# A change to a kernel

A Trainium2 kernel in Tile. Each change is traced through the code before it is run; then its result is given, and at the end why.

## The inputs

From the reference program:

~~~python
D_MODEL = 1024
BATCH = 1
SEQ = 256
DEPTH = 2
GRID_W = 64
CTX_LEN = 256
HEAD_DIM = 64
MIX_WIDTH = D_MODEL
A_HEADS = MIX_WIDTH // (2 * HEAD_DIM)
A_WIDTH = A_HEADS * HEAD_DIM
DECAY_LORA = 64
ICLR_LORA = 64
GATE_LORA = 128
B_HEADS = MIX_WIDTH // (2 * HEAD_DIM)
B_KV_HEADS = 2
WINDOW = 128
BLOCK = 128
C_HEADS = MIX_WIDTH // (2 * HEAD_DIM)
NA_KH = 8
NA_KW = 16
NA_QC = 16
NA_KC = 32
D_HEADS = MIX_WIDTH // (2 * HEAD_DIM)
D_KV_HEADS = 2
D_FF = 4 * D_MODEL
ROPE_BASE = 10000.0
NORM_EPS = 1e-6
GN_EPS = 64e-5
NEG_INF = -1e30
ATTN_SCALE = HEAD_DIM ** -0.5
N_EVEN = (DEPTH + 1) // 2
N_ODD = DEPTH // 2
A_IN = 3 * A_WIDTH + 2 * DECAY_LORA + 2 * ICLR_LORA + GATE_LORA
B_IN = (B_HEADS + 2 * B_KV_HEADS) * HEAD_DIM
C_IN = 3 * C_HEADS * HEAD_DIM
D_IN = (D_HEADS + 2 * D_KV_HEADS) * HEAD_DIM
EVEN_IN = A_IN + B_IN
ODD_IN = C_IN + D_IN
DEPTH_2 = 1
NSA_HEADS = 8
NSA_KV_GROUPS = 2
NSA_GROUP = NSA_HEADS // NSA_KV_GROUPS
NSA_HEAD_DIM = 64
ROPE_THETA = 500000.0
def setup_inputs(seed=0):
    out = dict(first_inputs(seed))
    for name, value in second_inputs(seed + 1).items():
        if name != "x":
            out[name + "_2"] = value
    return out
def setup_inputs(seed=0):
    import zlib
    import numpy as np
    out = dict(_drawn_inputs(seed))
    spreads = {}
    factors = {'a_w2': 8.0,
     'a_a0': 4.377,
     'a_gn_w': 3.195,
     'a_gn_b': 6.48,
     'b_sink': 8.0,
     'd_q_gain': 8.0,
     'd_k_gain': 8.0,
     'norm_mix_w_2': 4.207,
     'cmp_pe_k_2': 64.0,
     'cmp_pe_v_2': 64.0,
     'ret_gn_w_2': 8.0,
     'norm_ffn_w_2': 13.117,
     'ffn_conv_b_2': 26.881,
     'norm_final_w_2': 7.788,
     'c_rpb': 3.006}
    for name, (base, spread) in spreads.items():
        noise = np.random.default_rng([zlib.crc32(name.encode()), seed]).standard_normal(out[name].shape)
        drawn = base * np.exp(spread * noise) if base else spread * noise
        out[name] = jnp.asarray(drawn.astype(out[name].dtype))
    for name, factor in factors.items():
        out[name] = (out[name] * factor).astype(out[name].dtype)
    return out
~~~

## The kernel

This version passes the check below. Parts that the changes do not touch are left out, as marked.

~~~python
import math
from contextlib import ExitStack
import numpy as np
import concourse.bass as bass
import concourse.tile as tile
from concourse import mybir
from concourse._compat import with_exitstack
F32 = mybir.dt.float32
F32R = mybir.dt.float32r
AF = mybir.ActivationFunctionType
OP = mybir.AluOpType
AX = mybir.AxisListType
# ... lines 13 to 49 left out
    on = (d < 16)[:, None]
# ... lines 51 to 102 left out
_COFF, _CSIZE = {}, {}
# ... lines 104 to 123 left out
def body(ctx: ExitStack, tc: tile.TileContext, A, out, dbg=None):
    nc = tc.nc
    V, S, G, T = nc.vector, nc.scalar, nc.gpsimd, nc.tensor
    R = lambda ap: ap.bitcast(F32)
    cp = ctx.enter_context(tc.tile_pool(name="cp", bufs=1))
    sm = ctx.enter_context(tc.tile_pool(name="sm", bufs=4))
    psp = ctx.enter_context(tc.tile_pool(name="psp", bufs=1, space=PSUM))
# ... lines 131 to 137 left out
    B_D = ring(0, 1)
    B_S, B_P, B_O = ring(2, 3, 4), ring(5, 6), ring(7)
    B_N, B_A = ring(6, 7), ring(7)
# ... lines 141 to 145 left out
    def load_const(g, pool):
        t_ = pool.tile([128, _CSIZE[g]], F32, name="cst_" + g)
# ... lines 148 to 155 left out
    def vec(n, i=0, k=None):
        o, w = _PV[n]
        return pv[:, o + i:o + (w if k is None else i + k)]
# ... lines 159 to 162 left out
        G.tensor_scalar(r, x, scale, eps, op0=OP.mult, op1=OP.add)
# ... lines 164 to 167 left out
    def wraw(W, r0, kt, c0, n, name="raw"):
        t_ = hl[0].tile([128, 1024], F32, name=name, tag="raw", bufs=hl[1])
        v_ = t_[:, :kt * n].rearrange("p (k c) -> p k c", k=kt)
# ... lines 171 to 173 left out
        raw, _ = wraw(W, r0, kt, c0, n)
        hi = hl[0].tile([128, 1024], F32R, name="whi", tag="whi")
# ... lines 176 to 189 left out
        T.matmul(p_, wh, xh, start=first, stop=False)
        T.matmul(p_, wh, xl, start=False, stop=False)
        T.matmul(p_, wl, xh, start=False, stop=last)
    def mmX(p_, xh, xl, wh, wl, first, last):
        T.matmul(p_, xh, wh, start=first, stop=False)
        T.matmul(p_, xh, wl, start=False, stop=False)
        T.matmul(p_, xl, wh, start=False, stop=last)
    def gemm_T(W, cols, xh, xl, evac, halves=0, toks=(0, 512), kt=8):
# ... lines 198 to 200 left out
        while i < len(cols):
# ... lines 202 to 208 left out
            pts = [(B_H if grp < halves else B_D)("psT") for _ in take]
# ... lines 210 to 225 left out
        V.tensor_tensor(dst_l, src, R(dst_h), op=OP.subtract)
# ... lines 227 to 231 left out
        S.activation(th, vec(n), AF.Tanh, scale=0.5)
        t2 = sm.tile([128, 8], F32, name="sth2", tag="sth2", bufs=1)
        V.scalar_tensor_tensor(t2, th, 1.0, vec(n), op0=OP.add, op1=OP.mult)
        V.tensor_scalar(sT[:, :, i], t2, 0.5, None, op0=OP.mult)
    def ada_chunk(l, j, pool=None, bank=None):
        p_ = (bank or B_A)("psA")
# ... lines 238 to 250 left out
        q_ = (bank or B_A)("psA2")
# ... lines 252 to 259 left out
    def gain_vec(gname, l, part, who, name, o=0, n=8):
        t_ = cp.tile([128, n], F32, name=name)
        V.scalar_tensor_tensor(t_, adaT[l][:, 8 * part + o:8 * part + o + n, who], 1.0, vec(gname, 8 * l + o, n),
                               op0=OP.add, op1=OP.mult)
        return t_
    def bcast_rows(pool, tvec, name, tag, scale=1.0):
        o = pool.tile([128, 1024], F32, name=name, tag=tag)
        for h in range(2):
            p_ = B_N("psB")
# ... lines 269 to 271 left out
            S.activation(o[:, h * 512:(h + 1) * 512], p_, AF.Copy, scale=scale)
        return o
    def gain_rows(pool, gname, l, part, who, name, tag):
        t_ = sm.tile([128, 8], F32, name="gt_" + name, tag="gt", bufs=2)
        V.scalar_tensor_tensor(t_, adaT[l][:, 8 * part:8 * part + 8, who], 1.0, vec(gname, 8 * l, 8), op0=OP.add,
                               op1=OP.mult)
        return bcast_rows(pool, t_, "gr_" + name, tag)
    def gate_rows(pool, l, part, gname, who, name, tag):
        t_ = sm.tile([128, 8], F32, name="gt_" + name, tag="gt", bufs=2)
        V.tensor_tensor(t_, adaT[l][:, 8 * part:8 * part + 8, who], vec(gname, 8 * l, 8), op=OP.mult)
        return bcast_rows(pool, t_, "gr_" + name, tag, 32.0)
    def shift_rows(l, part, who, name):
        t_ = sm.tile([128, 8], F32, name="st_" + name, tag="gt", bufs=2)
        V.tensor_copy(t_, adaT[l][:, 8 * part:8 * part + 8, who])
        p_ = B_N("psSh")
        T.transpose(p_[0:8, 0:128], t_, ident)
# ... lines 288 to 290 left out
    def rstd_of(pieces, name):
        ss = sm.tile([128, 2], F32, name="ss" + name, tag="ss")
        for i, ap in enumerate(pieces):
# ... lines 294 to 300 left out
    HS = (slice(0, 512), slice(512, 1024))
    def diag_of(r, name):
        d = sm.tile([128, 128], F32, name="dg" + name, tag="dg", bufs=2)
        V.tensor_scalar(d, ident, r, 32.0, op0=OP.mult, op1=OP.mult)
        return d
    def norm_T(pool, h, grow, s8, uh, ul, name):
# ... lines 307 to 311 left out
        for half in range(2):
            p_ = B_N("psN")
            if s8 is not None:
                for j in range(4):
                    f = 4 * half + j
                    T.matmul(p_[:, j * 128:(j + 1) * 128], s8, ident[0:8, f:f + 1].to_broadcast([8, 128]),
                             start=j == 0, stop=False, skip_group_check=True)
            for j in range(4):
                f = 4 * half + j
                T.matmul(p_[:, j * 128:(j + 1) * 128], gx[:, f * 128:(f + 1) * 128], d, start=s8 is None, stop=True,
                         skip_group_check=True)
            fs = slice(4 * half, 4 * half + 4)
            split(uh[:, fs, :], ul[:, fs, :], p_.rearrange("p (f t) -> p f t", f=4))
    def post_norm_add(pool, h, o_parts, grow, name):
        r = rstd_of(o_parts, name)
        t_ = pool.tile([128, 1024], F32, name="pn" + name, tag="xn")
        for x, ap in zip(HS, o_parts):
            V.tensor_tensor(t_[:, x], ap, grow[:, x], op=OP.mult)
        for x in HS:
            V.scalar_tensor_tensor(h[:, x], t_[:, x], r, h[:, x], op0=OP.mult, op1=OP.add)
    opened = []
    def opool(name, bufs=1, side=None):
# ... lines 334 to 349 left out
    def hsrc(i):
        src = A["ctx"] if i < 2 else A["x"]
        return src[0, (i % 2) * 128:(i % 2) * 128 + 128, :]
    tok = lambda i: slice(i * 128, (i + 1) * 128)
    xT = un.tile([128, 8, 512], F32, name="xT", tag="xT", bufs=1)
    for i in range(4):
# ... lines 356 to 358 left out
        for half in range(2):
            p_ = B_6("psN")
            for j in range(4):
                f = 4 * half + j
                T.matmul(p_[:, j * 128:(j + 1) * 128], h_[:, f * 128:(f + 1) * 128], d, start=True, stop=True)
            o_ = xT[:, 4 * half:4 * half + 4, tok(i)]
            pv_ = p_.rearrange("p (f t) -> p f t", f=4)
            if half:
                V.tensor_copy(o_, pv_)
            else:
                S.activation(o_, pv_, AF.Copy)
    uh = up.tile([128, 8, 512], F32R, name="uh", tag="uh")
    ul = up.tile([128, 8, 512], F32R, name="ul", tag="ul")
    def modulated(kh):
        gs = {w: gain_vec("g_pre_mix", 0, 1, w, f"gs0{w}{kh}", 4 * kh, 4) for w in (LAT, CTX)}
        for j in range(4):
            f = 4 * kh + j
            u_ = un.tile([128, 512], F32, name="u_", tag="u_")
            for w in (CTX, LAT):
                c_ = slice(256 * (1 - w), 256 * (1 - w) + 256)
                if (j + w) % 2:
                    S.activation(u_[:, c_], xT[:, f, c_], AF.Identity, scale=gs[w][:, j:j + 1],
                                 bias=adaT[0][:, f, w:w + 1])
# ... lines 382 to 384 left out
            S.activation(uh[:, f, :], u_, AF.Copy)
            (G if j == 1 else V).tensor_tensor(ul[:, f, :], u_, R(uh[:, f, :]), op=OP.subtract)
    c0m = cp.tile([128, 15], F32, name="c0m")
    V.tensor_tensor(c0m, vec("a_mu_prev"), vec("a_mu_next"), op=OP.add)
# ... lines 389 to 398 left out
    def evac_a(j, p_):
        d_ = pT_of(j)
        S.activation(d_, p_, AF.Identity, scale=c0m[:, j:j + 1])
        V.scalar_tensor_tensor(s3(d_)[:, :, 1:256], s3(p_)[:, :, 0:255], vec("a_mu_prev", j, 1), s3(d_)[:, :, 1:256],
                               op0=OP.mult, op1=OP.add)
        V.scalar_tensor_tensor(s3(d_)[:, :, 0:255], s3(p_)[:, :, 1:256], vec("a_mu_next", j, 1), s3(d_)[:, :, 0:255],
                               op0=OP.mult, op1=OP.add)
        if j == 12:
            S.activation(d_, d_, AF.Tanh)
# ... lines 408 to 441 stand in the diff
    ada_chunk(0, 0, un)
    ada_chunk(0, 2, un)
    for kh in range(2):
        modulated(kh)
# ... lines 446 to 449 left out
        for pr, (c0, tags) in enumerate(groups):
            wh, wl = ws[pr] if pr < 2 else wchunk(W_in, kh * 512, 4, c0, 256)
            for x in range(2):
                if kh == 0:
                    pts[pr, x] = B_6("psT")
                for k in range(4):
                    mmW(pts[pr, x], wh[:, k, x * 128:(x + 1) * 128], wl[:, k, x * 128:(x + 1) * 128],
                        uh[:, 4 * kh + k, :], ul[:, 4 * kh + k, :], kh + k == 0, kh == 1 and k == 3)
# ... lines 458 to 470 stand in the diff
            hs = heads[2 * pr:2 * pr + 2]
            pts, nm = [], sm.tile([128, 2], F32, name="nm", tag="nm")
# ... lines 473 to 480 stand in the diff
                if bias is not None:
                    for ap, o, n in bias(hd):
                        V.tensor_tensor(p_[:, o:o + n], p_[:, o:o + n], ap, op=OP.add)
                V.tensor_reduce(nm[:, x:x + 1], p_[:, :nk], axis=AX.X, op=OP.max, negate=True)
            if rq is not None:
                V.tensor_tensor(nm, nm, rq(hs), op=OP.mult)
            if sink is not None:
                V.tensor_tensor(nm, nm, sink(hs), op=OP.min)
            sums = sm.tile([128, 2], F32, name="sums", tag="sums")
            P = pool.tile([128, 2, nk], F32, name="P", tag="P", bufs=2)
            for x, hd in enumerate(hs):
                sc = 1.0 if rq is None else rq(hs)[:, x:x + 1]
                S.activation(P[:, x, :], pts[x][:, :nk], AF.Exp, bias=nm[:, x:x + 1], scale=sc,
                             accum_out=sums[:, x:x + 1])
            if sink is not None:
                es = sm.tile([128, 2], F32, name="es", tag="es")
                V.tensor_tensor(es, nm, sink(hs), op=OP.subtract)
# ... lines 498 to 502 left out
            PT = [pool.tile([128, nk], F32, name="PT", tag="PT", bufs=4) for x in range(2)]
            for x in range(2):
                tr = B_P("psP")
                for j in range(nt):
                    T.transpose(tr[:, j * 128:(j + 1) * 128], P[:, x, j * 128:(j + 1) * 128], ident)
                if x % 2:
                    V.tensor_copy(PT[x], tr[:, :nk])
                else:
                    S.activation(PT[x], tr[:, :nk], AF.Copy)
            for j in range(nt):
                for x, hd in enumerate(hs):
                    T.matmul(o_[x * 64:x * 64 + 64, pr * 128:pr * 128 + 128], vf(hd, j),
                             PT[x][:, j * 128:(j + 1) * 128], start=j == 0, stop=j == nt - 1)
        ov = o_[:, :256].rearrange("p (a t) -> p a t", a=2)
        S.activation(dst_h, ov, AF.Copy)
        V.tensor_tensor(dst_l, ov, R(dst_h), op=OP.subtract)
    moB = [mob.tile([128, 4, 512], F32R, name=n) for n in ("moBh", "moBl")]
    nsink = cp.tile([128, 8], F32, name="nsink")
    G.dma_start(nsink, bass.AP(tensor=A["b_sink"].tensor, offset=A["b_sink"].offset, ap=[[0, 128], [1, 8]]))
    V.tensor_scalar(nsink, nsink, -1.0, None, op0=OP.mult)
    def b_attn():
        for seq in (0, 1):
            for i in range(2):
# ... lines 526 to 542 stand in the diff
    proj_a = lambda js: gemm_T(W_in, [(j * 128, 128, j) for j in js], uh, ul, evac_a)
    proj_a((12, 13, 14) + tuple(x * 4 + t for t in range(4) for x in range(3)))
    cpool(cm_at, cm_attB, cm_u)
    cm_rw, rw = opool("rw", side="right")
# ... lines 547 to 557 left out
    V.tensor_scalar(hw0, vec("a_w0"), 0.5, None, op0=OP.mult)
    V.tensor_scalar(ha0, vec("a_a0"), 0.5, None, op0=OP.mult)
    V.tensor_scalar(hka, vec("a_k_a"), 0.5, None, op0=OP.mult)
# ... lines 561 to 563 left out
    def kappa(t):
        kk = kkt[t] = mix.tile([128, 512], F32, name=f"kk{t}", tag="kk", bufs=2)
        S.activation(kk, pT_of(4 + t), AF.Identity, scale=vec("a_k_k", t, 1))
        sq = rw.tile([128, 512], F32, name="sq", tag="sqk")
        V.tensor_tensor(sq, kk, kk, op=OP.mult)
# ... lines 569 to 575 left out
        p_ = B_PREP("psr")
# ... lines 577 to 580 left out
        p_ = B_PREP("psr")
        T.matmul(p_, cst["hsel2"][0:2, :], rnT, start=True, stop=True)
        V.tensor_tensor(kk, kk, p_, op=OP.mult)
# ... lines 584 to 587 left out
    for t_ in S0s:
        V.memset(t_, 0.0)
    s0n = [0]
    NY = 3
    TPs = [rw.tile([128, 2, 2, 2, 64], F32, name=f"TP{i}") for i in range(NY)]
# ... lines 593 to 599 stand in the diff
    def rwkv_par(n, t, d, s):
        nm = "f" if d == 0 else "b"
        y = n % NY
        pp, pi = B_PREP, B_INV[y]
        kk, bv, rT, kT, vT = kkt[t], bvt[t], pT_of(t), pT_of(4 + t), pT_of(8 + t)
        col = d * 4 + t
        x64 = slice(64 * d, 64 * d + 64)
        tk = slice(256 * s, 256 * s + 256)
        tl = lambda shape, name, tag, bufs=1: rw.tile(shape, F32, name=name, tag=tag, bufs=bufs)
# ... lines 609 to 611 left out
        S.activation(sg, pw, AF.Tanh, scale=0.5, bias=hw0[:, col:col + 1])
# ... lines 613 to 619 left out
        S.activation(E1, cs, AF.Exp, scale=-hc)
        lam = tl([128, 4], "lam", f"lam{y}")
        G.tensor_copy(lam, c4(E1)[:, :, 63 if d == 0 else 0])
        G.tensor_tensor(sg, cs, sg, op=OP.subtract)
        S.activation(sg, sg, AF.Exp, scale=-hc)
        S.activation(cs, cs, AF.Exp, scale=hc)
# ... lines 626 to 628 left out
        S.activation(ic, pa, AF.Tanh, scale=0.5, bias=ha0[:, col:col + 1])
# ... lines 630 to 642 left out
        else:
            V.tensor_tensor(ic, ic, bv[:, tk], op=OP.add)
            V.scalar_tensor_tensor(ic, ic, vec("a_r_k", t, 1), rT[:, tk], op0=OP.mult, op1=OP.mult)
# ... lines 646 to 654 left out
        for c in range(4):
            for hh in range(2):
                T.matmul(gp[hh][:, c * 128:(c + 1) * 128], bk8[HF[hh], c * 128:(c + 1) * 128], kr[HF[hh], :, c, :],
# ... lines 658 to 663 left out
        for e in range(2):
            G.tensor_tensor(GA[HF[e]].rearrange("p h c x -> p (h c) x"),
                            GK[HF[e], :, :, e, :].rearrange("p h c x -> p (h c) x"),
                            cst["i64"][HF[e], None, :].to_broadcast([64, 4, 64]), op=OP.add)
        p_ = pp("pbk")
        for c in range(4):
            T.transpose(p_[:, c * 128:(c + 1) * 128], bk8[:, c * 128:(c + 1) * 128], ident)
        for hh in range(2):
            o4 = Gt[:, hh, :, :, 64:128].rearrange("p c e x -> p (c e) x")
            S.activation(o4, p_.rearrange("p (c hx) -> p c hx", c=4)[:, :, 64 * hh:64 * hh + 64], AF.Copy)
        KX = tl([128, 2, 2, 128], "KX", f"KQ{y}")
        RHS = tl([128, 2, 2, 2, 64], "RHS", f"RHS{y}")
        p_ = pp("pkv")
# ... lines 677 to 682 left out
        S.activation(KX[:, :, :, 0:64], pk4, AF.Copy)
        S.activation(RHS[64:128, :, :, 0, :], pv4[0:64], AF.Copy)
        S.activation(RHS[0:64, :, :, 1, :], pv4[64:128], AF.Copy)
        for e in range(2):
            G.memset(RHS[HF[e], :, :, e, :], 0.0)
# ... lines 688 to 690 left out
        for hh in range(2):
            for c in range(2):
                for e in range(2):
                    T.matmul(p4[HF[e], hh, c, :], GK[:, hh, c, e, :], RHS[:, hh, c, e, :], start=True, stop=True)
        S.activation(KX[:, :, :, 64:128], p4, AF.Copy)
        lv = cst["lv_" + nm]
        def lvb(i, sl=slice(0, 128)):
# ... lines 698 to 701 left out
        src = Sx
        for i in range(1, 6):
            for e in range(2):
                V.transpose(TP[HF[e], :, :, e, :].rearrange("p h c x -> p (h c) x"), f4(src[HF[e]]))
                for c in range(2):
                    S.activation(SP[HF[c], :, e, c, :], src[HF[e], :, c, :], AF.Copy)
            q4 = q3(pi("pq"))
            for hh in range(2):
                for c in range(2):
                    T.matmul(q4[HF[c], hh], GA[:, hh, c, :], TP[:, hh, c].rearrange("p e x -> p (e x)"), start=True,
# ... lines 712 to 714 left out
            src = q3(pi("psx"))
            for hh in range(2):
                for e in range(2):
                    T.matmul(src[HF[e], hh], Qm[:, hh, e, :], SP[:, hh, e].rearrange("p c x -> p (c x)"), start=True,
                             stop=True)
        for e in range(2):
            S.activation(SP[HF[e], :, :, e, :], src[HF[e]], AF.Copy)
        p5 = pi("pwu").rearrange("p (h c x) -> p h c x", h=2, c=2)
        for hh in range(2):
            for c in range(2):
                for e in range(2):
                    T.matmul(p5[HF[e], hh, c, :], SP[:, hh, c, e, :], KX[:, hh, c, :], start=True, stop=True)
        for e in range(2):
            S.activation(TP[HF[e], :, :, e, :], p5[HF[e], :, :, 0:64], AF.Copy)
            S.activation(RHS[HF[e], :, :, e, :], p5[HF[e], :, :, 64:128], AF.Copy, scale=-1.0)
        QM = tl([128, 4, 128], "QM", f"KQ{y}")
        for e in range(2):
            p6 = pi("pqm")[:, :256].rearrange("p (c x) -> p c x", c=2)
            for c in range(2):
                for hh in range(2):
                    T.matmul(p6[HF[hh], c, :], TP[:, hh, c, e, :], Gt[:, hh, c, e, :], start=True, stop=True)
            V.tensor_tensor(QM[:, e::2, 0:64], kr[:, 1, e::2, :], p6[:, :, 0:64], op=OP.subtract)
            V.tensor_tensor(QM[:, e::2, 64:128], cst["i64"][:, None, :].to_broadcast([128, 2, 64]), p6[:, :, 64:128],
                            op=OP.subtract)
# ... lines 739 to 743 left out
    def rwkv_rec(n, t, d, s, st):
# ... lines 745 to 766 left out
        for e in range(2):
            src = yp[0:64].rearrange("p (c e) h x -> p c e (h x)", e=2)[:, :, e, :]
            dst = yN[HF[e], 2 * s:2 * s + 2, :]
# ... lines 770 to 782 left out
    def rwkv_out(t, ss=(0, 1)):
# ... lines 784 to 791 left out
        V.tensor_tensor(y3, y3, mu[:, :2 * n, None].to_broadcast([128, 2 * n, 64]), op=OP.subtract)
# ... lines 793 to 798 left out
        p_ = B_A("pyt")
# ... lines 800 to 839 left out
    if dbg == "mix0":
        for t in range(8):
            m_ = (moA if t < 4 else moB)[0]
            nc.sync.dma_start(out[0, 128 * (t % 2):128 * (t % 2) + 128, (t // 2) * 256:(t // 2) * 256 + 256],
                              R(m_[:, t % 4, 256:512]))
# ... lines 845 to 853 left out
    def proj_rows(W, x_of, tiles, done, order=(0, 1, 2, 3), between=None):
        ps = {i: B_O0("pso") for i in tiles}
        for n_, q in enumerate(order):
# ... lines 857 to 860 left out
        if between is not None:
# ... lines 862 to 868 left out
    def ff1_evac(pool, hh, hl_, p_, n):
# ... lines 870 to 873 left out
        V.tensor_tensor(hl_, r_, R(hh), op=OP.subtract)
# ... lines 875 to 881 left out
    def after_mix0(i, parts):
        post_norm_add(un, h[i], parts, gr[who(i)], f"pm0{i}")
        norm_T(un, h[i], gn[who(i)], s8[who(i)], uh[:, :, tok(i)], ul[:, :, tok(i)], f"f0{i}")
# ... lines 885 to 906 left out
    for b in range(8):
# ... lines 908 to 911 left out
        for i in range(4):
            for ch in range(2):
# ... lines 914 to 918 left out
                if b == 0:
                    S.activation(a_, p_, AF.Copy)
# ... lines 921 to 927 left out
    for i in range(4):
        norm_T(un, h[i], gn[who(i)], s8[who(i)], uh[:, :, tok(i)], ul[:, :, tok(i)], f"m1{i}")
# ... lines 930 to 937 left out
    cm_mx, mx = opool("mx1", side="left")
    cm_at, at = opool("at1", side="right")
    moh = mop.tile([128, 8, 256], F32R, name="mo1h")
    mol = mop.tile([128, 8, 256], F32R, name="mo1l")
# ... lines 942 to 949 stand in the diff
        ws = wrows(W, 0, 8, c0, n)
        for i in tiles:
            p_ = B_D("psX")
            for k in range(8):
                mmX(p_[:, :n], uh[:, k, i * 128:(i + 1) * 128], ul[:, k, i * 128:(i + 1) * 128], *ws[k], k == 0, k == 7)
            evac(i, p_)
    gemm_T(W_in, [(512 + t * 128, 128, t) for t in range(4)], uh, ul, lambda t, p_: S.activation(kC[:, t, :], p_, AF.Copy),
           halves=2)
    gemm_T(W_in, [(t * 128, 128, t) for t in range(4)], uh, ul,
           lambda t, p_: S.activation(qC[:, t, :], p_[:, :256], AF.Copy, scale=0.125), toks=(256, 512))
    rows_gemm(W_in, 1024, 512, range(4), lambda i, p_: S.activation(vC[:, i, :], p_, AF.Copy))
    load_const("c2", mx)
    rpb = A["c_rpb"][0]
    ssq = mx.tile([128, 2, 8], F32, name="ssq")
    ssk = mx.tile([128, 4, 2], F32, name="ssk")
    rT_ = mx.tile([128, 8, 219], F32, name="rpbT")
    for ql in range(2):
# ... lines 967 to 981 stand in the diff
        for g in range(2):
# ... lines 983 to 1003 stand in the diff
        for i in range(4):
            T.matmul(s_[:, i * 2:i * 2 + 2], sq[:, i * 128:(i + 1) * 128], cst["hsel"], start=True, stop=True)
        V.tensor_copy(ssk, s_[:, 0:8].rearrange("p (i x) -> p i x", i=4))
        rk = rsqrt(ssk.rearrange("p i x -> p (i x)"), 1.0 / 64, EPS, 8, "rk")
        p2 = B_P("prk")
        for i in range(4):
            T.transpose(p2[0:2, i * 128:(i + 1) * 128], rk[:, 2 * i:2 * i + 2], ident)
        rkT = sm.tile([2, 512], F32, name="rkT", tag="junk4", bufs=1)
# ... lines 1012 to 1020 stand in the diff
    r_ = rsqrt(ssq.rearrange("p i x -> p (i x)"), 1.0, 64 * EPS, 16, "rq")
    V.tensor_copy(rqd.rearrange("p i x -> p (i x)"), r_)
# ... lines 1023 to 1031 stand in the diff
            ada_chunk(1, 8 + 2 * i + g, bank=B_D)
    cpool(cm_at, cm_mx)
    cpool(cm_u)
    cm_u, up = opool("u2", side="right")
    cm_un, un = opool("un2", side="right")
# ... lines 1037 to 1044 left out
    tok = lambda i: slice(i * 128, (i + 1) * 128)
    def after_mix1(i, parts):
        post_norm_add(un, hx[i], parts, grm, f"pm1{i}")
        norm_T(un, hx[i], gnf, s8f, uh[:, :, tok(i)], ul[:, :, tok(i)], f"f1{i}")
    proj_rows(A["w_out"][1], lambda k, i: (moh[:, k, tok(i)], mol[:, k, tok(i)]), range(2), after_mix1)
# ... lines 1050 to 1053 left out
    for b in range(8):
# ... lines 1055 to 1058 left out
        for i in range(2):
            for ch in range(2):
                for k in range(4):
                    mmX(pacc[i][ch], hh[:, k, tok(i)], hlo[:, k, tok(i)], *ws[ch][k], b == 0 and k == 0,
# ... lines 1063 to 1072 left out
    def drow(pool, n, name, tag):
        t_ = pool.tile([128, 1024], F32, name=name, tag=tag)
        G.dma_start(t_, bass.AP(tensor=A[n].tensor, offset=A[n].offset, ap=[[0, 128], [1, 1024]]))
        return t_
    gns = drow(res, "norm_mix_w_2", "gns", "h0")
    for i in range(2):
        norm_T(un, hx[i], gns, None, uh[:, :, tok(i)], ul[:, :, tok(i)], f"s0{i}")
    cpool(cm_un)
    cm_ss, ss_ = opool("ss", side="left")
    load_const("c3", ss_)
    oTh = ss_.tile([128, 4, 256], F32R, name="oTh")
    oTl = ss_.tile([128, 4, 256], F32R, name="oTl")
    cm_ns, ns = opool("ns", side="left")
# ... lines 1086 to 1092 stand in the diff
    G.memset(XC, 0.0)
    def evac_cmp(x, p_):
        for par in range(2):
            for g in range(2):
                src = p_[64 * g:64 * g + 64, par:256:2]
                for a in range(2):
                    S.activation(XC[64 * par:64 * par + 64, x, 8 * a:8 * a + 8, g, 0:15],
                                 src[:, 8 * a:8 * a + 120].rearrange("p (c j) -> p j c", j=8), AF.Copy)
        pe = vec("cmp_pe_k_2" if x == 0 else "cmp_pe_v_2")
        V.tensor_tensor(XC[:, x].rearrange("p j g c -> p j (g c)"), XC[:, x].rearrange("p j g c -> p j (g c)"),
                        pe[:, :, None].to_broadcast([128, 16, 32]), op=OP.add)
    def evac_n(tag, p_):
        nm, t = tag
        if nm == "c":
            evac_cmp(t, p_)
# ... lines 1108 to 1117 stand in the diff
            pg = B_P("pgn")
            for i in range(2):
                T.transpose(pg[:, 24 * i:24 * i + 24], th[0:24, 128 * i:128 * i + 128], ident[0:24, 0:24])
            V.tensor_scalar(gN.rearrange("p i c -> p (i c)"), pg[:, 0:48], 0.5, 0.5, op0=OP.mult, op1=OP.add)
        else:
            v_ = sm.tile([128, 512], F32, name="vtmp", tag="junk4", bufs=1)
            S.activation(v_[:, :256], p_[:, :256], AF.Copy)
            v_rows(vN[:, t], v_, 2)
# ... lines 1126 to 1129 left out
    for x, nm in enumerate("kv"):
# ... lines 1131 to 1135 left out
    h4 = ns.tile([128, 512], F32, name="h4")
    S.activation(h4, ph, AF.Copy)
    hid = B_P("hid")
    for j in range(4):
        T.matmul(hid[:, 32 * j:32 * j + 32], h4[:, 128 * j:128 * j + 128], cst["sel32"], start=True, stop=True)
    hx_ = ns.tile([128, 128], F32, name="hx_")
    hq = ns.tile([128, 128], F32, name="hq")
    S.activation(hx_, hid[:, :128], AF.Copy)
    S.activation(hq, hid[:, :128], AF.Square)
    V.tensor_scalar(hq, hq, 0.044715, 1.0, op0=OP.mult, op1=OP.add)
    V.tensor_tensor(hq, hq, hx_, op=OP.mult)
    S.activation(hq, hq, AF.Tanh, scale=math.sqrt(2.0 / math.pi))
    V.scalar_tensor_tensor(hq, hq, 1.0, hx_, op0=OP.add, op1=OP.mult)
    hidk = ns.tile([128, 2, 32], F32, name="hidk")
    V.tensor_scalar(hidk.rearrange("p a b -> p (a b)"), hq[:, 0:64], 0.5, None, op0=OP.mult)
    hidv = ns.tile([128, 2, 2, 4, 16], F32, name="hidv")
# ... lines 1152 to 1154 left out
    w2k = ns.tile([128, 2, 2, 64], F32, name="w2k")
    w2v = ns.tile([128, 2, 64], F32, name="w2v")
# ... lines 1157 to 1159 left out
    pc = B_P("pc")
# ... lines 1161 to 1164 left out
    kcb = ns.tile([128, 2, 2, 16], F32, name="kcb")
# ... lines 1166 to 1168 left out
    vcb = ns.tile([128, 8, 64], F32, name="vcb")
    V.tensor_tensor(vcb, pc[:, 64:128][:, None, :].to_broadcast([128, 8, 64]),
                    cst["m16"][:, :, None].to_broadcast([128, 8, 64]), op=OP.mult)
    def n_attn(i):
        nt, nk = i + 1, 128 * (i + 1)
        g3 = gN[:, i, :].rearrange("p (h j) -> p h j", j=3)
        sc = B_S("psC")
        for t in range(4):
            T.matmul(sc[:, t * 32:t * 32 + 32], qN[:, t, tok(i)], kcb[:, t // 2].rearrange("p e c -> p (e c)"), start=True,
                     stop=True)
        Pc = at.tile([128, 8, 16], F32, name="Pc", tag="Pc")
# ... lines 1180 to 1182 left out
        V.tensor_reduce(mx_, Pc, axis=AX.X, op=OP.max)
        V.tensor_tensor(Pc, Pc, mx_[:, :, None].to_broadcast([128, 8, 16]), op=OP.subtract)
        S.activation(Pc, Pc, AF.Exp)
        su = sm.tile([128, 8], F32, name="suc", tag="va")
        V.tensor_reduce(su, Pc, axis=AX.X, op=OP.add)
# ... lines 1188 to 1191 left out
        tp = B_P("ptc")
        T.transpose(tp[:, :128], Pc.rearrange("p h c -> p (h c)"), ident)
        PcT = at.tile([128, 128], F32, name="PcT", tag="PcT")
        S.activation(PcT, tp[:, :128], AF.Copy)
        for g in range(2):
            o_ = B_O("psO")
            for pr in range(2):
                t = 2 * g + pr
                hs = [2 * t, 2 * t + 1]
                T.matmul(o_[:, pr * 128:(pr + 1) * 128], vcb[:, 2 * t:2 * t + 2].rearrange("p e d -> p (e d)"), PcT,
                         start=pr == 0, stop=False, skip_group_check=True)
                nm = sm.tile([128, 4], F32, name="nmn", tag="nmn")
                pts = []
# ... lines 1205 to 1213 stand in the diff
                P = at.tile([128, 4, 256], F32, name="P", tag="P", bufs=2)[:, :, :nk]
                su = sm.tile([128, 4], F32, name="sun", tag="sun")
                for x in range(2):
                    for w in range(2):
                        q = 2 * x + w
                        S.activation(P[:, q, :], pts[x][:, w, :nk], AF.Exp, bias=nm[:, q:q + 1], accum_out=su[:, q:q + 1])
# ... lines 1220 to 1224 left out
                PT = [at.tile([128, 512], F32, name="PT", tag="PT", bufs=4) for x in range(2)]
                wj = [(w, j) for w in range(2) for j in range(nt)]
                for x in range(2):
                    tr = B_P("psP")
                    for n_, (w, j) in enumerate(wj):
                        T.transpose(tr[:, n_ * 128:(n_ + 1) * 128], P[:, 2 * x + w, j * 128:(j + 1) * 128], ident)
                    n_ = 128 * len(wj)
                    (V.tensor_copy if x else lambda a, b: S.activation(a, b, AF.Copy))(PT[x][:, :n_], tr[:, :n_])
                for n_, (w, j) in enumerate(wj):
# ... lines 1234 to 1238 left out
            S.activation(oTh[:, 2 * g:2 * g + 2, tok(i)], ov, AF.Copy)
            V.tensor_tensor(oTl[:, 2 * g:2 * g + 2, tok(i)], ov, R(oTh[:, 2 * g:2 * g + 2, tok(i)]), op=OP.subtract)
    for i in range(2):
        n_attn(i)
    qk = ss_.tile([128, 2, 4, 256], F32, name="qk", tag="qk")
# ... lines 1244 to 1246 left out
    V.tensor_scalar(hg, vec("ret_gn_w_2"), 0.5, None, op0=OP.mult)
    def evac_r(j, p_):
        x, hd = divmod(j, 4)
        S.activation(qk[:, x, hd, :], p_[:, :256], AF.Copy, scale=1.0 if x == 0 else 128 ** -0.5)
        rope_T(sm, qk[:, x, hd, :], "p_ret", "ret_cos", "ret_sin")
    gemm_T(W_in, [(1304 + j * 128, 128, j) for j in range(8)], uh, ul, evac_r, toks=(0, 256))
    for ch in range(2):
        rows_gemm(W_in, 2328 + ch * 512, 512, range(2),
                  lambda i, p_: S.activation(vR[:, i, ch * 512:(ch + 1) * 512], p_, AF.Copy))
    def evac_g(j, p_):
        th = sm.tile([128, 256], F32, name="thg", tag="ropeb", bufs=2)
        S.activation(th, p_[:, :256], AF.Tanh, scale=0.5)
        V.scalar_tensor_tensor(th, th, 1.0, p_[:, :256], op0=OP.add, op1=OP.mult)
        S.activation(sgr[:, j, :], th, AF.Identity, scale=hg[:, j:j + 1])
# ... lines 1261 to 1263 left out
    def gate_in(part, name):
        gm = ss_.tile([128, 8, 256], F32, name=name, tag="gm")
        def ev(j, p_):
            S.activation(gm[:, j, :], p_[:, :256], AF.Tanh, scale=0.5)
# ... lines 1268 to 1279 left out
    for hd in range(4):
        q_, k_ = qk[:, 0, hd, :], qk[:, 1, hd, :]
        PT = r2.tile([128, 2, 256], F32, name="PTr", tag="PTr", bufs=2)
        p_ = B_S("psSr")
        T.matmul(p_[:, 0:256], k_[:, 0:128], q_, start=True, stop=True)
        T.matmul(p_[:, 256:384], k_[:, 128:256], q_[:, 128:256], start=True, stop=True)
        dk = cst["decay"][:, hd * 256:(hd + 1) * 256]
        V.tensor_tensor(PT[:, 0, :], p_[:, 0:256], dk, op=OP.mult)
        V.tensor_tensor(PT[:, 1, 0:128], p_[:, 256:384], dk[:, 0:128], op=OP.mult)
        p_ = B_P("pso")
        mv = sm.tile([128, 2], F32, name="mv", tag="ss")
        for i in range(2):
            o = p_[:, i * 256:(i + 1) * 256]
            for jt in range(i + 1):
                T.matmul(o, PT[:, jt, (i - jt) * 128:(i - jt) * 128 + 128], vR[:, jt, hd * 256:(hd + 1) * 256],
                         start=jt == 0, stop=jt == i)
        p3 = p_.rearrange("p (i x) -> p i x", i=2)
        V.tensor_reduce(mv, p3, axis=AX.X, op=OP.add)
        V.tensor_scalar(mv, mv, 1.0 / 256, None, op0=OP.mult)
        va = sm.tile([128, 2], F32, name="var", tag="nm")
        for i in range(2):
            o = oN[i][:, hd * 256:(hd + 1) * 256]
            V.tensor_scalar(o, p3[:, i, :], mv[:, i:i + 1], None, op0=OP.subtract)
# ... lines 1303 to 1305 left out
        for i in range(2):
            o = oN[i][:, hd * 256:(hd + 1) * 256]
            V.tensor_scalar(o, o, rs[:, i:i + 1], None, op0=OP.mult)
        p_ = B_S("psT")
        for e in range(2):
            for i in range(2):
                T.transpose(p_[:, e * 256 + i * 128:e * 256 + i * 128 + 128],
                            oN[i][:, hd * 256 + e * 128:hd * 256 + e * 128 + 128], ident)
        o_ = r2.tile([128, 512], F32, name="orr", tag="orr", bufs=2)
        V.tensor_tensor(o_, p_, sgr[:, 2 * hd:2 * hd + 2, :].rearrange("p a t -> p (a t)"), op=OP.mult)
        split(orh[:, 2 * hd:2 * hd + 2, :].rearrange("p a t -> p (a t)"),
              orl[:, 2 * hd:2 * hd + 2, :].rearrange("p a t -> p (a t)"), o_)
    gm = gate_in(1, "gmb")
    mgh = ss_.tile([128, 8, 256], F32R, name="mgh", tag="qk")
    mgl = ss_.tile([128, 8, 256], F32R, name="mgl", tag="vR")
    def evac_yb(j, p_):
        t_ = r2.tile([128, 256], F32, name="yb", tag="yb", bufs=2)
        V.tensor_tensor(t_, p_[:, :256], gm[:, j, :], op=OP.mult)
        V.tensor_tensor(t_, t_, accv(j), op=OP.add)
        split(mgh[:, j, :], mgl[:, j, :], t_)
# ... lines 1326 to 1331 left out
    def after_mix2(i, parts):
        for q in range(2):
            V.tensor_tensor(hx[i][:, q * 512:(q + 1) * 512], hx[i][:, q * 512:(q + 1) * 512], parts[q], op=OP.add)
        norm_T(un, hx[i], gnf2, None, uh[:, :, tok(i)], ul[:, :, tok(i)], f"s1{i}")
    proj_rows(A["w_mix_out_2"][0], lambda k, i: (mgh[:, k, tok(i)], mgl[:, k, tok(i)]), range(2), after_mix2)
# ... lines 1337 to 1341 left out
    def conv(dst, p_, c):
        w_ = lambda j: vec("ffn_conv_w_2", j * 44 + c, 1)
        S.activation(dst, p_, AF.Identity, scale=w_(2), bias=vec("ffn_conv_b_2", c, 1))
        V.scalar_tensor_tensor(dst[:, 1:], p_[:, 0:255], w_(1), dst[:, 1:], op0=OP.mult, op1=OP.add)
        V.scalar_tensor_tensor(dst[:, 2:], p_[:, 0:254], w_(0), dst[:, 2:], op0=OP.mult, op1=OP.add)
    def up_pair(j0, hh, hlo, o):
        wg, wv = [[wchunk(W_up, k0 * 128, 4, c, 256) for k0 in (0, 4)] for c in (j0 * 128, 2816 + j0 * 128)]
        for j in range(2):
            p_ = B_D("psU")
            for q, w in enumerate((wg, wv)):
# ... lines 1352 to 1360 left out
            S.activation(th, cg, AF.Tanh, scale=0.5)
# ... lines 1362 to 1371 left out
    for b in range(6):
# ... lines 1373 to 1375 left out
        nk = 4 if b < 5 else 2
# ... lines 1377 to 1388 left out
        V.tensor_scalar(grow_, grow_, r, 32.0, op0=OP.mult, op1=OP.mult)
# ... lines 1390 to 1416 left out
~~~

## The check

Each version is built for the chip and then run in the instruction-level simulator with its race detector on. The run must end, and the outputs must be finite and agree with the reference within bounds. A version can fail by a data race, a semaphore race, a deadlock, NaN or inf, wrong values, a read of memory that it has not written, or a refusal by the build. The simulator fills memory that was never written with NaN and refuses most reads of bytes that still belong to an earlier tile. Tile gives a tile its slot at its first write; tiles of one tag take their slots in the order in which the code first writes them, while other ready work may be reordered; a deadlock over slots is found when the kernel is built.

## Change 1, to the kernel above

~~~diff
--- before.py
+++ after.py
@@ -408,34 +408,44 @@
         if j == 14:
             S.activation(d_, d_, AF.Tanh, scale=0.5)
             V.tensor_scalar(d_, d_, 0.5, 0.5, op0=OP.mult, op1=OP.add)
-    def rope_T(pool, x, pname, cname, sname):
-        p_ = B_P("psR")
+    def rope_T(pool, x, pname, cname, sname, bank=B_P):
+        p_ = bank("psR")
         T.matmul(p_[:, :256], cst[pname], x, start=True, stop=True)
         b_ = pool.tile([128, 256], F32, name="ropeb", tag="ropeb", bufs=2)
         V.tensor_tensor(b_, p_[:, :256], cst[sname], op=OP.mult)
         V.tensor_tensor(x, x, cst[cname], op=OP.mult)
         V.tensor_tensor(x, x, b_, op=OP.add)
-    def v_rows(dst, src, n):
-        p_ = B_P("psV")
+    def v_rows(dst, src, n, bank=B_P):
+        p_ = bank("psV")
         for i in range(n):
             T.transpose(p_[:, i * 128:(i + 1) * 128], src[:, i * 128:(i + 1) * 128], ident)
         S.activation(dst, p_[:, :n * 128].rearrange("p (i f) -> p i f", i=n), AF.Copy)
-    def swap_halves(dst, src):
-        V.tensor_copy(dst[0:64], src[64:128])
-        V.tensor_copy(dst[64:128], src[0:64])
+    HF = (slice(0, 64), slice(64, 128))
+    def stack_q(dst, src):
+        for x in range(2):
+            S.activation(dst[HF[x], x, :], src[HF[x]], AF.Copy)
+            V.tensor_tensor(dst[HF[1 - x], x, :], src[HF[x]], R(dst[HF[x], x, :]), op=OP.subtract)
+    def stack_k(dh, dl, src):
+        for g in range(2):
+            for x in (g, 1 - g):
+                S.activation(dh[HF[x], g, :], src[HF[g]], AF.Copy)
+                V.tensor_tensor(dl[HF[x], g, :], src[HF[g]], R(dh[HF[g], g, :]), op=OP.subtract)
     def evac_b(tag, p_):
         nm, t = tag
         if nm == "q":
-            S.activation(qB[:, t, :], p_, AF.Copy, scale=0.125)
-            rope_T(sm, qB[:, t, 256:512], "p_ax", "ax_cos", "ax_sin")
+            q_ = attB.tile([128, 512], F32, name="qB_", tag="qB_", bufs=2)
+            S.activation(q_, p_, AF.Copy, scale=0.125)
+            rope_T(sm, q_[:, 256:512], "p_ax", "ax_cos", "ax_sin", B_N)
+            stack_q(qB[:, 2 * t:2 * t + 2, :], q_)
         elif nm == "k":
-            S.activation(kB[:, 0, :], p_, AF.Copy)
-            rope_T(sm, kB[:, 0, 256:512], "p_ax", "ax_cos", "ax_sin")
-            swap_halves(kB[:, 1, :], kB[:, 0, :])
+            k_ = attB.tile([128, 512], F32, name="kB_", tag="qB_", bufs=2)
+            S.activation(k_, p_, AF.Copy)
+            rope_T(sm, k_[:, 256:512], "p_ax", "ax_cos", "ax_sin", B_N)
+            stack_k(kB[0], kB[1], k_)
         else:
             v_ = sm.tile([128, 512], F32, name="vtmp", tag="junk4", bufs=1)
             S.activation(v_, p_, AF.Copy)
-            v_rows(vBn, v_, 4)
+            v_rows(vBn, v_, 4, B_N)
     W_in = A["w_in_even"][0]
     pts = {}
     groups = ((2432, (("k", 0), ("v", 0))), (1920, (("q", 0), ("q", 1))), (2176, (("q", 2), ("q", 3))))
@@ -458,13 +468,13 @@
     cpool(cm_un)
     cm_attB, attB = opool("attB", side="left")
     cm_at, at = opool("at0", side="right")
-    qB = attB.tile([128, 4, 512], F32, name="qB")
-    kB = attB.tile([128, 2, 512], F32, name="kB")
+    qB = attB.tile([128, 8, 512], F32R, name="qB")
+    kB = [attB.tile([128, 2, 512], F32R, name=n) for n in ("kBh", "kBl")]
     vBn = attB.tile([128, 4, 128], F32, name="vBn")
     for pr in range(3):
         for x in range(2):
             evac_b(groups[pr][1][x], pts[pr, x])
-    def attn4(pool, heads, qf, kf, vf, nk, dst_h, dst_l, sink=None, bias=None, rq=None, flip=None):
+    def attn4(pool, heads, qk, vf, nk, dst_h, dst_l, sink=None, bias=None, rq=None, flip=None):
         nt = nk // 128
         o_ = B_O("psO")
         for pr in range(2):
@@ -473,8 +483,9 @@
             for x, hd in enumerate(hs):
                 p_ = B_S("psS")
                 pts.append(p_)
-                for kap, o in kf(hd):
-                    T.matmul(p_[:, o:o + kap.shape[-1]], qf(hd), kap, start=True, stop=flip is None)
+                prs = qk(hd)
+                for y, (qa, ka) in enumerate(prs):
+                    T.matmul(p_[:, :nk], qa, ka, start=y == 0, stop=flip is None and y == len(prs) - 1)
                 if flip is not None:
                     ap, o, n = flip(hd)
                     T.matmul(p_[:, o:o + n], cst["flip"], ap, start=False, stop=True)
@@ -526,17 +537,15 @@
                 for g in range(2):
                     tok = seq * 256 + i * 128
                     heads = [4 * g + x for x in range(4)]
-                    qf = lambda hd: qB[64 * (hd % 2):64 * (hd % 2) + 64, hd // 2, tok:tok + 128]
-                    def kf(hd):
-                        t_ = kB[64 * (hd % 2):64 * (hd % 2) + 64, 0 if hd % 2 == g else 1, :]
-                        return [(t_[:, 0:256], 0)] if seq == 0 else [(t_, 0)]
+                    nk = 512 if seq else 256
+                    qk = lambda hd: [(qB[:, hd, tok:tok + 128], kB[a][:, g, :nk]) for a in range(2)]
                     vf = lambda hd, j: vBn[:, j, g * 64:g * 64 + 64]
                     bias = None
                     if seq:
                         m_ = cst["bandA"] if i == 0 else cst["bandB"]
                         o = 256 + 128 if i == 0 else 256
                         bias = lambda hd: [(m_, o, 128)]
-                    attn4(at, heads, qf, kf, vf, 512 if seq else 256,
+                    attn4(at, heads, qk, vf, nk,
                           moB[0][:, 2 * g:2 * g + 2, tok:tok + 128], moB[1][:, 2 * g:2 * g + 2, tok:tok + 128],
                           sink=lambda hs: nsink[:, hs[0]:hs[0] + 2], bias=bias)
     b_attn()
@@ -593,7 +602,6 @@
     SPs = [rw.tile([128, 2, 2, 2, 64], F32, name=f"SP{i}") for i in range(NY)]
     for t_ in TPs + SPs:
         V.memset(t_, 0.0)
-    HF = (slice(0, 64), slice(64, 128))
     hc = CDEC * 0.5
     c4 = lambda ap: ap.rearrange("p (c x) -> p c x", c=4)
     c22 = lambda ap: ap.rearrange("p (c e x) -> p c e x", c=2, e=2)
@@ -942,8 +950,8 @@
     kC = mx.tile([128, 4, 512], F32, name="kC")
     qC = mx.tile([128, 4, 256], F32, name="qC")
     vC = mx.tile([128, 4, 512], F32, name="vC")
-    kD = mx.tile([128, 2, 512], F32, name="kD")
-    qD = mx.tile([128, 4, 256], F32, name="qD")
+    kD = [mx.tile([128, 2, 512], F32R, name=n) for n in ("kDh", "kDl")]
+    qD = mx.tile([128, 8, 256], F32R, name="qD")
     vD = mx.tile([128, 4, 128], F32, name="vD")
     W_in = A["w_in_odd"][0]
     def rows_gemm(W, c0, n, tiles, evac):
@@ -967,15 +975,15 @@
         nc.sync.dma_start(rT_[64 * ql:64 * ql + 64], bass.AP(
             tensor=rpb.tensor, offset=rpb.offset + (5 - ql) * 31 + 15 - 63, ap=[[1, 64], [465, 8], [1, 219]]))
     def c_attn(i, g):
-        bC = mx.tile([128, 4, 256], F32, name="bC", tag="bC", bufs=2)
+        bC = mx.tile([128, 4, 256], F32, name="bC", tag="bC", bufs=1)
         r0 = rT_[:, 4 * g:4 * g + 4, 62 * (1 - i):62 * (1 - i) + 157]
         rows = bass.AP(tensor=r0.tensor, offset=r0.offset, ap=[list(r0.ap[0]), [219, 4], [31, 4], [1, 64]])
         G.tensor_tensor(bC.rearrange("p x (r c) -> p x r c", r=4), rows,
                         cst["colm"][:, None, None, :].to_broadcast([128, 4, 4, 64]), op=OP.add)
         half = lambda hd: slice(64 * (hd % 2), 64 * (hd % 2) + 64)
         ts_ = slice(i * 128, (i + 1) * 128)
-        attn4(at, [4 * g + x for x in range(4)], lambda hd: qC[half(hd), hd // 2, ts_],
-              lambda hd: [(kC[half(hd), hd // 2, :], 0)], lambda hd, j: vC[:, j, hd * 64:hd * 64 + 64], 512,
+        attn4(at, [4 * g + x for x in range(4)], lambda hd: [(qC[half(hd), hd // 2, ts_], kC[half(hd), hd // 2, :])],
+              lambda hd, j: vC[:, j, hd * 64:hd * 64 + 64], 512,
               moh[:, 2 * g:2 * g + 2, ts_], mol[:, 2 * g:2 * g + 2, ts_],
               flip=lambda hd: (bC[:, hd % 4, :], 256, 256))
     for i in range(2):
@@ -983,21 +991,24 @@
             c_attn(i, g)
             ada_chunk(1, 4 + 2 * i + g, bank=B_D)
     def evac_qd(t, p_):
-        S.activation(qD[:, t, :], p_[:, :256], AF.Identity, scale=vec("d_q_gain"))
+        q_ = mx.tile([128, 256], F32, name="qD_", tag="qD_", bufs=1)
+        S.activation(q_, p_[:, :256], AF.Identity, scale=vec("d_q_gain"))
         sq = sm.tile([128, 512], F32, name="sqd", tag="junk4", bufs=1)
         S.activation(sq[:, :256], p_[:, :256], AF.Square)
         s_ = B_P("pssq")
         for i in range(2):
             T.matmul(s_[:, i * 2:i * 2 + 2], sq[:, i * 128:(i + 1) * 128], cst["hsel"], start=True, stop=True)
         V.tensor_copy(ssq[:, :, 2 * t:2 * t + 2], s_[:, 0:4].rearrange("p (i x) -> p i x", i=2))
-        rope_T(sm, qD[:, t, :], "p_ax", "ax_cos", "ax_sin")
+        rope_T(sm, q_, "p_ax", "ax_cos", "ax_sin")
+        stack_q(qD[:, 2 * t:2 * t + 2, :], q_)
     def evac_kvd(tag, p_):
         if tag == "v":
             v_ = sm.tile([128, 512], F32, name="vtmp", tag="junk4", bufs=1)
             S.activation(v_, p_, AF.Copy)
             v_rows(vD, v_, 4)
             return
-        S.activation(kD[:, 0, :], p_, AF.Identity, scale=vec("d_k_gain"))
+        k_ = mx.tile([128, 512], F32, name="kD_")
+        S.activation(k_, p_, AF.Identity, scale=vec("d_k_gain"))
         sq = sm.tile([128, 512], F32, name="sqd", tag="junk4", bufs=1)
         S.activation(sq, p_, AF.Square)
         s_ = B_P("pssk")
@@ -1012,9 +1023,9 @@
         V.tensor_copy(rkT, p2[0:2, :])
         p3 = B_P("prb")
         T.matmul(p3, cst["hsel2"][0:2, :], rkT, start=True, stop=True)
-        V.tensor_tensor(kD[:, 0, :], kD[:, 0, :], p3, op=OP.mult)
-        rope_T(sm, kD[:, 0, 256:512], "p_ax", "ax_cos", "ax_sin")
-        swap_halves(kD[:, 1, :], kD[:, 0, :])
+        V.tensor_tensor(k_, k_, p3, op=OP.mult)
+        rope_T(sm, k_[:, 256:512], "p_ax", "ax_cos", "ax_sin")
+        stack_k(kD[0], kD[1], k_)
     gemm_T(W_in, [(2048, 128, "k"), (2176, 128, "v")], uh, ul, evac_kvd)
     gemm_T(W_in, [(1536 + t * 128, 128, t) for t in range(4)], uh, ul, evac_qd, toks=(256, 512))
     rqd = mx.tile([128, 2, 8], F32, name="rqd")
@@ -1023,9 +1034,7 @@
     for i in range(2):
         for g in range(2):
             ts_ = slice(i * 128, (i + 1) * 128)
-            half = lambda hd: slice(64 * (hd % 2), 64 * (hd % 2) + 64)
-            attn4(at, [4 * g + x for x in range(4)], lambda hd: qD[half(hd), hd // 2, ts_],
-                  lambda hd: [(kD[half(hd), 0 if hd % 2 == g else 1, :], 0)],
+            attn4(at, [4 * g + x for x in range(4)], lambda hd: [(qD[:, hd, ts_], kD[a][:, g, :]) for a in range(2)],
                   lambda hd, j: vD[:, j, g * 64:g * 64 + 64], 512,
                   moh[:, 4 + 2 * g:6 + 2 * g, ts_], mol[:, 4 + 2 * g:6 + 2 * g, ts_],
                   rq=lambda hs: rqd[:, i, hs[0]:hs[0] + 2])
@@ -1086,7 +1095,8 @@
     cm_at, at = opool("at2", side="right")
     W_in = A["w_in_2"][0]
     qN = ns.tile([128, 4, 256], F32, name="qN")
-    kN = ns.tile([128, 2, 2, 256], F32, name="kN")
+    qS = ns.tile([128, 8, 256], F32R, name="qS")
+    kN = [ns.tile([128, 2, 2, 256], F32R, name=n) for n in ("kNh", "kNl")]
     vN = ns.tile([128, 2, 2, 128], F32, name="vN")
     XC = ns.tile([128, 2, 16, 2, 16], F32, name="XC")
     gN = ns.tile([128, 2, 24], F32, name="gN")
@@ -1108,10 +1118,12 @@
         elif nm == "q":
             S.activation(qN[:, t, :], p_[:, :256], AF.Copy, scale=0.125)
             rope_T(sm, qN[:, t, :], "p_nsa", "nsa_cos", "nsa_sin")
+            stack_q(qS[:, 2 * t:2 * t + 2, :], qN[:, t, :])
         elif nm == "k":
-            S.activation(kN[:, t, 0, :], p_[:, :256], AF.Copy)
-            rope_T(sm, kN[:, t, 0, :], "p_nsa", "nsa_cos", "nsa_sin")
-            swap_halves(kN[:, t, 1, :], kN[:, t, 0, :])
+            k_ = ns.tile([128, 256], F32, name="kN_", tag="kN_", bufs=1)
+            S.activation(k_, p_[:, :256], AF.Copy)
+            rope_T(sm, k_, "p_nsa", "nsa_cos", "nsa_sin")
+            stack_k(kN[0][:, :, t, :], kN[1][:, :, t, :], k_)
         elif nm == "g":
             th = sm.tile([128, 512], F32, name="thn", tag="junk4", bufs=1)
             S.activation(th[0:24, :256], p_[0:24, :256], AF.Tanh, scale=0.5)
@@ -1205,9 +1217,8 @@
                 for x, hd in enumerate(hs):
                     p_ = B_S("psS")
                     pts.append(p_.rearrange("p (w k) -> p w k", w=2))
-                    for w in range(2):
-                        T.matmul(pts[x][:, w, :nk], qN[64 * x:64 * x + 64, t, tok(i)],
-                                 kN[64 * x:64 * x + 64, w, 0 if x == g else 1, :nk], start=True, stop=True)
+                    for a in range(2):
+                        T.matmul(pts[x][:, :, :nk], qS[:, hd, tok(i)], kN[a][:, g, :, :nk], start=a == 0, stop=a == 1)
                     dg = pts[x][:, :, nk - 128:nk]
                     V.tensor_tensor(dg, dg, cst["causal"][:, None, :].to_broadcast([128, 2, 128]), op=OP.add)
                     V.tensor_reduce(nm[:, 2 * x:2 * x + 2], pts[x][:, :, :nk], axis=AX.X, op=OP.max, negate=True)
~~~

### Trace

1. The diff by hunk.
- `rope_T` and `v_rows` gain a `bank` argument with default `B_P`. `swap_halves` goes. `HF` moves up; `stack_q` and `stack_k` are new. `evac_b` stages in tag `qB_` (2 slots of 2 KiB) and uses `B_N` (banks 6, 7).
- `qB` becomes [128,8,512] F32R; `kB` becomes a pair of [128,2,512] F32R.
- `attn4` takes one `qk(hd)` list in place of `qf`, `kf`, and runs an accumulation group over it. `b_attn` follows.
- The later `HF` is removed.
- `kD` becomes a pair, `qD` [128,8,256] F32R; `bC` goes from 2 slots to 1; `c_attn` passes a one-pair list.
- `evac_qd` and `evac_kvd` stage in `qD_` (1 slot) and `kD_`; the D attention uses pairs.
- `ns` gets `qS`, a `kN` pair indexed (g, w), and `kN_` (1 slot); `n_attn` does two matmuls per head over both w.

2. Names. `HF` is now bound before `stack_q` is defined, and all its later users still see it. `bank=B_P` is evaluated at the `def`; `B_S, B_P, B_O = ring(2, 3, 4), ring(5, 6), ring(7)` and `B_N, B_A = ring(6, 7), ring(7)` stand far earlier. `attB` is read inside `evac_b`, which first runs after `cm_attB, attB = opool(...)`. The parameter `qk` of `attn4` shadows the later tile `qk`, and in `b_attn` it is a local. The printed callers no longer name `swap_halves`, `qf` or `kf`.

3. `stack_q`, by hand, t=0. x=0: ACT writes `dst[0:64, 0]` = hi(q0); VectorE writes `dst[64:128, 0]` = `src[0:64] - R(dst[0:64, 0])` = lo(q0). x=1: ACT writes `dst[64:128, 1]` = hi(q1), VectorE `dst[0:64, 1]` = lo(q1). Each of the two slots is filled on all 128 partitions. At t=3 slots 6 and 7 are filled. All 8 slots have a writer before `qB[:, hd, ...]` is read.

4. `stack_k`. g=0: x goes 0, 1. x=0 writes `dh[0:64,0]`, then `dl[0:64,0] = src[0:64] - R(dh[0:64,0])`; x=1 writes `dh[64:128,0]` from `src[0:64]`, then `dl[64:128,0]` from the same inputs. g=1: x goes 1, 0, so `dh[64:128,1]` comes first, and it is what both subtracts read. Would another order read `dh` unwritten? With x=0 first at g=1 it would; `for x in (g, 1 - g)` puts the needed half first, so here no. Every byte of `dh` and `dl` gets written.

5. Does the contraction give q·k? For head hd the stationary column holds hi and lo on opposite halves, and `kB[0][:, g]` holds kh on both: qh·kh + ql·kh. With `kB[1]`: qh·kl + ql·kl. The sum is (qh+ql)·(kh+kl). Which half holds hi does not matter. The old choice `0 if hd % 2 == g else 1` selected kv head g; slot g is copied from `src[HF[g]]`, the same head.

6. Operand rules. VectorE reads two SBUF inputs that both start at HF[x] in `stack_q` and at HF[g] in `stack_k`; only the output is on the other half. The hang the Trainium skill describes under "Two Vector instructions with no wait between them" needs two SBUF inputs starting in different quadrants, so none of these can start it. An ACT write to the other half already appears in `S.activation(RHS[64:128, ...], pv4[0:64], AF.Copy)`. F32R outputs of ACT and of a VectorE subtract are the form of `split`. Both matmul operands are F32R in each pair; in `c_attn` both are F32, as is the flip matmul in the same bank.

7. Flags in `attn4`. Two pairs, no flip: y=0 start, y=1 `stop`, with all nk columns written both times. One pair with flip: start at y=0, stop False, then `start=False, stop=True` on columns 256 to 511, whose bits the first matmul set. N is 512 at most, one bank. With seq=0, nk=256 on both sides.

8. `evac_b` and banks. Six `pts` come from `B_6`, whose definition is in the lines left out. Could the staging slots block? The tiles of tag `qB_` are k, q0, q1, q2, q3. q1's copy out of PSUM waits for k's slot, which is freed after `rope_T` and `stack_k`. If the rope needed a bank held by `pts[2, 1]`, whose reader waits for a `qB_` slot, a cycle would close. With `B_P` that could occur on bank 5. The hunk passes `B_N`, banks 6 and 7. If `B_6` is banks 0 to 5, both are free of `pts`, and the chain k, v, q0, ... runs forward: each rope writes 6 or 7, VectorE reads it, the bank frees. The six-bank group beside `ring(6, 7)` fits that, but the ring line is not printed.

9. Earlier holders of 6 and 7 are the `ada_chunk` tiles, whose readers (`adaT`) precede the gemm in data order. `psV` writes bank 6 or 7 with four transposes, and one activation reads it; no reader waits for a later tile of those banks. `vtmp` takes `junk4` once there.

10. `bC` with one slot: four `c_attn` calls. Call 2's GpSimd add waits for call 1's last flip matmul, and those matmuls need nothing from call 2. It serialises and cannot cycle.

11. `evac_qd`: `qD_` one slot, t=0..3. t=1's ACT write waits for `stack_q` of t=0, whose inputs are `q_` and the rope from `B_P`; the gemm's bank waits behind it, forward only. The square still reads `p_`, not `q_`, so `ssq` is unchanged. In `evac_kvd`, `k_` is multiplied by `p3` on all 512 columns, roped on 256:512, then stacked; `ssk` also comes from `p_`.

12. N part. `stack_k(kN[0][:, :, t, :], ...)`: the view is [128, g, 256]; t is the branch w. `kN[a][:, g, :, :nk]` is [128,2,nk], and the output `pts[x][:, :, :nk]` is [128,2,nk] with w step 256. i=0: 2×128 columns; i=1: 2×256 = 512 columns, one bank. a=0 starts and clears the bank, a=1 adds on the same columns. `dg` and the max read only columns below nk. `qN` stays F32 for `kcb`. `qS` slot hd = 2t+x matches `hs = [2 * t, 2 * t + 1]`. `kN_` has one slot and two users in order.

13. Precision. lo×lo is kept, so this split has one term more than `mmW`; the gains of 8 in `d_q_gain` and `d_k_gain` enlarge the scores, but hi plus lo carries nearly the whole fp32 value.

14. Space per partition: attB +8 (qB) +4 (kB) +4 (staging) = +16 KiB; mx +4 +4 +1 +2 −4 = +7 KiB; ns +4 +8 +1 = +13 KiB. The pools left out keep the totals from being formed. `cm_un` is closed before attB opens.

15. Weighing. Values, indices, flags and first writes all hold. The riskiest new access is the rope write to PSUM while six `pts` are live and staging has two slots; `B_N` in the `rope_T` calls closes it, given a `B_6` clear of 6 and 7. Next is space in attB or ns, which would be a build refusal. The forecast is that the version passes.

Verdict before the run: it passes the check (chance of passing: 83 in 100).

### Result

The version passed the check.

## Why change 1 passed

A near version deadlocked:

~~~text
DeadlockException: Deadlock detected!
Tile qB__627 (needed by I-628, InstActivation from kernel.py::437) is waiting for a slot of tag 'qB_' (without tag= or offset=, a tile's tag is its name) of pool 'attB' (bufs=2); all of that tag's slots are held by kB__591, qB__615.
Tile psR_593 (needed by I-594, InstMatmult from kernel.py::413) is waiting for a slot of tag 'b5' of pool 'psp' (bufs=1); all of that tag's slots are held by psT_421.
Tile psT_1344 (needed by I-1346, InstMatmult from kernel.py::190) is waiting for a slot of tag 'b0' of pool 'psp' (bufs=1); all of that tag's slots are held by psT_440.
[cut]
~~~

From that version to this one:

~~~diff
--- before.py
+++ after.py
@@ -409,6 +409,6 @@
             S.activation(d_, d_, AF.Tanh, scale=0.5)
             V.tensor_scalar(d_, d_, 0.5, 0.5, op0=OP.mult, op1=OP.add)
-    def rope_T(pool, x, pname, cname, sname):
-        p_ = B_P("psR")
+    def rope_T(pool, x, pname, cname, sname, bank=B_P):
+        p_ = bank("psR")
         T.matmul(p_[:, :256], cst[pname], x, start=True, stop=True)
         b_ = pool.tile([128, 256], F32, name="ropeb", tag="ropeb", bufs=2)
@@ -416,6 +416,6 @@
         V.tensor_tensor(x, x, cst[cname], op=OP.mult)
         V.tensor_tensor(x, x, b_, op=OP.add)
-    def v_rows(dst, src, n):
-        p_ = B_P("psV")
+    def v_rows(dst, src, n, bank=B_P):
+        p_ = bank("psV")
         for i in range(n):
             T.transpose(p_[:, i * 128:(i + 1) * 128], src[:, i * 128:(i + 1) * 128], ident)
@@ -436,15 +436,15 @@
             q_ = attB.tile([128, 512], F32, name="qB_", tag="qB_", bufs=2)
             S.activation(q_, p_, AF.Copy, scale=0.125)
-            rope_T(sm, q_[:, 256:512], "p_ax", "ax_cos", "ax_sin")
+            rope_T(sm, q_[:, 256:512], "p_ax", "ax_cos", "ax_sin", B_N)
             stack_q(qB[:, 2 * t:2 * t + 2, :], q_)
         elif nm == "k":
             k_ = attB.tile([128, 512], F32, name="kB_", tag="qB_", bufs=2)
             S.activation(k_, p_, AF.Copy)
-            rope_T(sm, k_[:, 256:512], "p_ax", "ax_cos", "ax_sin")
+            rope_T(sm, k_[:, 256:512], "p_ax", "ax_cos", "ax_sin", B_N)
             stack_k(kB[0], kB[1], k_)
         else:
             v_ = sm.tile([128, 512], F32, name="vtmp", tag="junk4", bufs=1)
             S.activation(v_, p_, AF.Copy)
-            v_rows(vBn, v_, 4)
+            v_rows(vBn, v_, 4, B_N)
     W_in = A["w_in_even"][0]
     pts = {}
~~~

The easiest place to break was `evac_b`: six `psT` accumulators stay live while staging tag `qB_` has two slots for five tiles (k, q0, q1, q2, q3). `rope_T(sm, k_[:, 256:512], "p_ax", "ax_cos", "ax_sin", B_N)` keeps it right, because `B_N` is `ring(6, 7)`.

In the near version the rope took its bank from `B_P`, `ring(5, 6)`. The message shows `psR_593` waiting for `b5`, held by `psT_421`, and `qB__627` waiting for a `qB_` slot, with `kB__591` and `qB__615` holding both. `qB__627` is the third staging tile, so q1. Likely `psT_421` is `pts[1, 1]`, which I-628 is to copy out, and `psR_593` is k's rope. Then the rope waits for the bank, the bank for I-628, I-628 for k's slot or q0's, k's slot for the rope, and q0's slot for its own rope, whose `B_P` bank is 5 again, behind k's. `psT_1344`, waiting on `b0`, is likely only queued behind it.

The message shows which tiles hold the slots; the rule behind it is that a slot frees only after every access to its tile. The older code copied `p_` straight into `qB` and `kB`, so no q or k copy waited for staging. Moving `psV` to `B_N` as well keeps `v_rows` off bank 5; that move alone was not run.

On a chip. No chip run of this version is shown, and a pass in the simulator leaves that open.

The trace in hindsight. The forecast was right. Step 8 decided it: it found the cycle that the near run shows, and the `B_N` arguments that break it.

Step 8, "a bank held by `pts[2, 1]`", names the wrong tile. The waiting tile is the third of the tag, q1, which is `pts[1, 1]`. Eight earlier `B_6` tiles put it on b5 if that ring is 0 to 5, and this fits `psT_421` on `b5` and `psT_440` on `b0`.

Step 9, "Earlier holders of 6 and 7 are the `ada_chunk` tiles", is false for 6: the calls before `evac_b` use the default `B_A`, `ring(7)`.

Step 8 rested on the unprinted `B_6` line and step 14 on unprinted pools. The pass settles for the build that banks and space suffice.

To carry over. When PSUM results are newly staged through a tag with fewer slots than live accumulators, check that the work which frees a staging slot needs no PSUM bank still held by an accumulator waiting to be staged.
